# Retuning how many closing weight chunks each GEMM holds back and multiplies in one batch

A Trainium2 kernel in Tile, reviewed for correctness before it was run.

## The reference

~~~python
import math
import jax, jax.numpy as jnp
from jax import lax
import numpy as np
D_MODEL = 2048
BATCH = 1
SEQ = 256
DEPTH = 2
HEAD_DIM = 128
MIX_WIDTH = D_MODEL
N_HEADS_DIFF = MIX_WIDTH // 2 // HEAD_DIM
DIFF_QK_DIM = HEAD_DIM // 2
N_HEADS_SWA = MIX_WIDTH // 2 // HEAD_DIM
N_KV_SWA = N_HEADS_SWA // 4
WINDOW = 128
BLOCK = 128
D_FF = 4 * D_MODEL
ROPE_THETA = 10000.0
EPS = 1e-6
N_MOD = 6
DIFF_W = N_HEADS_DIFF * HEAD_DIM
SWA_Q_W = N_HEADS_SWA * HEAD_DIM
SWA_KV_W = N_KV_SWA * HEAD_DIM
IN_WIDTH = 3 * DIFF_W + SWA_Q_W + 2 * SWA_KV_W
kernel_name = "hymba_style_diffattn_swa_encoder"
def rmsnorm(x, g):
    xf = x.astype(jnp.float32)
    y = xf * lax.rsqrt(jnp.mean(xf * xf, axis=-1, keepdims=True) + EPS)
    return y.astype(x.dtype) * g
def rope_tables(positions, dim):
    inv = ROPE_THETA ** (-jnp.arange(0, dim, 2, dtype=jnp.float32) / dim)
    ang = positions.astype(jnp.float32)[..., None] * inv
    return jnp.cos(ang), jnp.sin(ang)
def apply_rope(x, cos, sin):
    shp = cos.shape[:2] + (1,) * (x.ndim - 3) + cos.shape[-1:]
    cos = cos.reshape(shp).astype(x.dtype)
    sin = sin.reshape(shp).astype(x.dtype)
    x1, x2 = jnp.split(x, 2, axis=-1)
    return jnp.concatenate([x1 * cos - x2 * sin, x2 * cos + x1 * sin], axis=-1)
def diff_attention(q, k, v, lam, lam_init, subln_g, cos, sin):
    b, s, h = q.shape[:3]
    nb = s // BLOCK
    q = apply_rope(q, cos, sin) * (DIFF_QK_DIM ** -0.5)
    k = apply_rope(k, cos, sin)
    qb = jnp.moveaxis(q.reshape(b, nb, BLOCK, h, 2, DIFF_QK_DIM), 1, 0)
    def one_block(qblk):
        logits = jnp.einsum('bqhmd,bkhmd->bhmqk', qblk, k).astype(jnp.float32)
        p = jax.nn.softmax(logits, axis=-1)
        w = (p[:, :, 0] - lam * p[:, :, 1]).astype(v.dtype)
        return jnp.einsum('bhqk,bkhd->bqhd', w, v)
    o = lax.map(one_block, qb)
    o = jnp.moveaxis(o, 0, 1).reshape(b, s, h, HEAD_DIM)
    o = rmsnorm(o, subln_g) * (1.0 - lam_init)
    return o.reshape(b, s, h * HEAD_DIM)
def window_gqa_sink(q, k, v, sink, cos, sin):
    b, s, h, d = q.shape
    g = k.shape[2]
    r = h // g
    nb = s // BLOCK
    q = apply_rope(q, cos, sin) * (d ** -0.5)
    k = apply_rope(k, cos, sin)
    qb = q.reshape(b, nb, BLOCK, g, r, d)
    def band(t):
        tp = jnp.pad(t, ((0, 0), (BLOCK, BLOCK), (0, 0), (0, 0))).reshape(b, nb + 2, BLOCK, g, d)
        return jnp.concatenate([tp[:, :-2], tp[:, 1:-1], tp[:, 2:]], axis=2)
    kb, vb = band(k), band(v)
    qi = jnp.arange(BLOCK)[:, None]
    kj = jnp.arange(3 * BLOCK)[None, :]
    rel = kj - BLOCK - qi
    kpos = jnp.arange(nb)[:, None, None] * BLOCK + kj[None] - BLOCK
    mask = (jnp.abs(rel)[None] <= WINDOW) & (kpos >= 0) & (kpos < s)
    logits = jnp.einsum('bnqgrd,bnkgd->bngrqk', qb, kb).astype(jnp.float32)
    logits = jnp.where(mask[None, :, None, None], logits, -jnp.inf)
    sink_l = sink.astype(jnp.float32).reshape(1, 1, g, r, 1, 1)
    m = jnp.maximum(logits.max(axis=-1, keepdims=True), sink_l)
    e = jnp.exp(logits - m)
    p = e / (e.sum(axis=-1, keepdims=True) + jnp.exp(sink_l - m))
    o = jnp.einsum('bngrqk,bnkgd->bnqgrd', p.astype(v.dtype), vb)
    return o.reshape(b, s, h * d)
def setup_inputs(seed: int = 0) -> dict:
    key = jax.random.key(seed)
    ks = jax.random.split(key, 16)
    nrm = jax.random.normal
    x = nrm(ks[0], (BATCH, SEQ, D_MODEL), jnp.float32)
    c = nrm(ks[1], (BATCH, D_MODEL), jnp.float32)
    offsets = jax.random.randint(ks[2], (BATCH, 1), 0, SEQ, dtype=jnp.int32)
    positions = (offsets + jnp.arange(SEQ, dtype=jnp.int32)[None, :]).astype(jnp.int32)
    ada_w = nrm(ks[3], (DEPTH, D_MODEL, N_MOD * D_MODEL), jnp.float32) * (0.5 * D_MODEL ** -0.5)
    ada_b = nrm(ks[4], (DEPTH, N_MOD * D_MODEL), jnp.float32) * 0.1
    norm_mix = 1.0 + 0.05 * nrm(ks[5], (DEPTH, D_MODEL), jnp.float32)
    w_in = nrm(ks[6], (DEPTH, D_MODEL, IN_WIDTH), jnp.float32) * (D_MODEL ** -0.5)
    diff_lambda = nrm(ks[7], (DEPTH, 4, DIFF_QK_DIM), jnp.float32) * 0.1
    diff_subln = 1.0 + 0.05 * nrm(ks[8], (DEPTH, HEAD_DIM), jnp.float32)
    swa_sink = nrm(ks[9], (DEPTH, N_HEADS_SWA), jnp.float32)
    w_out = nrm(ks[10], (DEPTH, MIX_WIDTH, D_MODEL), jnp.float32) * (MIX_WIDTH ** -0.5)
    norm_mlp = 1.0 + 0.05 * nrm(ks[11], (DEPTH, D_MODEL), jnp.float32)
    w_up = nrm(ks[12], (DEPTH, D_MODEL, D_FF), jnp.float32) * (D_MODEL ** -0.5)
    w_down = nrm(ks[13], (DEPTH, D_FF, D_MODEL), jnp.float32) * (D_FF ** -0.5)
    final_norm = 1.0 + 0.05 * nrm(ks[14], (D_MODEL,), jnp.float32)
    return {"x": x, "c": c, "positions": positions, "ada_w": ada_w, "ada_b": ada_b,
            "norm_mix": norm_mix, "w_in": w_in, "diff_lambda": diff_lambda,
            "diff_subln": diff_subln, "swa_sink": swa_sink, "w_out": w_out,
            "norm_mlp": norm_mlp, "w_up": w_up, "w_down": w_down, "final_norm": final_norm}
def reference(x, c, positions, ada_w, ada_b, norm_mix, w_in, diff_lambda, diff_subln,
              swa_sink, w_out, norm_mlp, w_up, w_down, final_norm):
    b, s, _ = x.shape
    cos_a, sin_a = rope_tables(positions, DIFF_QK_DIM)
    cos_b, sin_b = rope_tables(positions, HEAD_DIM)
    c_act = jax.nn.silu(c)
    splits = np.cumsum([DIFF_W, DIFF_W, DIFF_W, SWA_Q_W, SWA_KV_W]).tolist()
    for layer in range(DEPTH):
        mod = c_act @ ada_w[layer] + ada_b[layer]
        sh1, sc1, g1, sh2, sc2, g2 = [t[:, None, :] for t in jnp.split(mod, N_MOD, axis=-1)]
        h = rmsnorm(x, norm_mix[layer]) * (1.0 + sc1) + sh1
        proj = h @ w_in[layer]
        qa, ka, va, qb, kb, vb = jnp.split(proj, splits, axis=-1)
        qa = qa.reshape(b, s, N_HEADS_DIFF, 2, DIFF_QK_DIM)
        ka = ka.reshape(b, s, N_HEADS_DIFF, 2, DIFF_QK_DIM)
        va = va.reshape(b, s, N_HEADS_DIFF, HEAD_DIM)
        lam_init = 0.8 - 0.6 * math.exp(-0.3 * layer)
        lp = diff_lambda[layer].astype(jnp.float32)
        lam = jnp.exp(jnp.sum(lp[0] * lp[1])) - jnp.exp(jnp.sum(lp[2] * lp[3])) + lam_init
        out_a = diff_attention(qa, ka, va, lam, lam_init, diff_subln[layer], cos_a, sin_a)
        qb = qb.reshape(b, s, N_HEADS_SWA, HEAD_DIM)
        kb = kb.reshape(b, s, N_KV_SWA, HEAD_DIM)
        vb = vb.reshape(b, s, N_KV_SWA, HEAD_DIM)
        out_b = window_gqa_sink(qb, kb, vb, swa_sink[layer], cos_b, sin_b)
        mixed = jnp.concatenate([out_a, out_b], axis=-1) @ w_out[layer]
        x = x + g1 * mixed
        h2 = rmsnorm(x, norm_mlp[layer]) * (1.0 + sc2) + sh2
        x = x + g2 * (jnp.square(jax.nn.relu(h2 @ w_up[layer])) @ w_down[layer])
    return rmsnorm(x, final_norm)
_drawn_inputs = setup_inputs
def setup_inputs(seed=0):
    import zlib
    import numpy as np
    out = dict(_drawn_inputs(seed))
    spreads = {}
    factors = {'norm_mix': 5.131, 'diff_subln': 4.892, 'swa_sink': 8.0}
    for name, (base, spread) in spreads.items():
        noise = np.random.default_rng([zlib.crc32(name.encode()), seed]).standard_normal(out[name].shape)
        drawn = base * np.exp(spread * noise) if base else spread * noise
        out[name] = __import__('jax').numpy.asarray(drawn.astype(out[name].dtype))
    for name, factor in factors.items():
        out[name] = (out[name] * factor).astype(out[name].dtype)
    return out
~~~

## The kernel before

This version passed the check below.

~~~python
import math
from collections import deque
from contextlib import ExitStack, nullcontext
import numpy as np
import concourse.bass as bass
import concourse.tile as tile
from concourse import mybir
from concourse._compat import with_exitstack
F32 = mybir.dt.float32
F32R = mybir.dt.float32r
BF16 = mybir.dt.bfloat16
I32 = mybir.dt.int32
AF = mybir.ActivationFunctionType
ALU = mybir.AluOpType
AX = mybir.AxisListType.X
PSUM = bass.MemoryType.PSUM
P = 128
S = 256
D = 2048
DEPTH = 2
NCH = D // P
FF = 4 * D
EPS = 1e-6
QA, KA, VA, QB, KB, VB = 0, 1024, 2048, 3072, 4096, 4352
HEADS = 8
DQK = 64
PARTS = (4, 4)
HP = 2
V_DVE = {(1, 0), (1, 3)}
TAB = 0
KV_AT = (3, 3)
WHOLE = {(0, 0, 0)}
SLICES = {(0, 0): (256, 512, 512, 512, 256), (0, 3): (512,) * 4, (1, 0): (512,) * 4, (1, 3): (512,) * 4}
RAW = 1024
TAIL = 2
GIN = [2, 4, 4, 6]
GUP = [8, 8]
RAWB, WB = 6, 8
R0 = ([2.6, 1.4, 1.4, 0.8], 0.75, 1.0)
R1 = ([1.2, 0.2], 0.55, 0.65, 0.65)
R2, R3 = (0.75, 0.75, 0.75), (0.6, 0.6, 0.6, 0.6)
RATES = [dict(zip(("win", "qb", "wout"), R0)), R1, dict(zip(("win", "qb", "wout"), R2)), R3]
NEG = -1.0e30
_TWO_PI = 2.0 * math.pi
def _cw_parts():
    parts, rest = [], _TWO_PI
    for bits in (8, 8, 8):
        e = math.floor(math.log2(rest))
        q = 2.0 ** (e - bits + 1)
        p = math.floor(rest / q) * q
        parts.append(p)
        rest -= p
    parts.append(float(np.float32(rest)))
    return parts
def shape_constants():
    cst = np.zeros((P, 3 * P + 16), np.float32)
    i = np.arange(P)
    cst[:, :P] = np.eye(P, dtype=np.float32)
    q, k = i[:, None], i[None, :]
    cst[:, P : 2 * P] = np.where(k <= q, 0.0, NEG)
    cst[:, 2 * P : 3 * P] = np.where(k >= q, 0.0, NEG)
    inv_a = (10000.0 ** (-np.arange(0, 64, 2) / 64)).astype(np.float32)
    inv_b = (10000.0 ** (-np.arange(0, 128, 2) / 128)).astype(np.float32)
    cst[:, 3 * P + 0] = inv_a[i % 32]
    cst[:, 3 * P + 1] = inv_b[i % 64]
    cst[:, 3 * P + 2] = np.where(i % 64 < 32, -1.0, 1.0)
    cst[:, 3 * P + 3] = np.where(i < 64, -1.0, 1.0)
    return cst
@with_exitstack
def encoder_trunk(
    ctx: ExitStack,
    tc: tile.TileContext,
    x, c, positions, ada_w, ada_b, norm_mix, w_in, diff_lambda, diff_subln,
    swa_sink, w_out, norm_mlp, w_up, w_down, final_norm, consts, out,
):
    nc = tc.nc
    def pool(name, bufs=1, **kw):
        return ctx.enter_context(tc.tile_pool(name=name, bufs=bufs, **kw))
    cp = pool("cp")
    bp = pool("bp", 24)
    rawp = pool("rawp", RAWB)
    wp = pool("wp", WB)
    adp = pool("adp", 1)
    tp = pool("tp", 5)
    ep = pool("ep", 4)
    wtp = pool("wtp", 3)
    sp = pool("sp", 4)
    accp = pool("accp", 2, space=PSUM)
    msp = pool("msp", 2, space=PSUM)
    lgp = pool("lgp", 2, space=PSUM)
    uid = [0]
    def nm(s):
        uid[0] += 1
        return f"{s}_{uid[0]}"
    def tmp(shape=(P, 2, S), dt=F32):
        return tp.tile(list(shape), dt, tag="tmp", name=nm("tmp"))
    def bslot(dt=F32R):
        return bp.tile([P, 2, 2, S], dt, tag="b", name=nm("b"))
    def acc_bank():
        return accp.tile([P, 2, 2, S], F32, tag="acc", name=nm("acc"))
    def misc_bank():
        return msp.tile([P, 2, S], F32, tag="misc", name=nm("misc"))
    def small(n, tag):
        return sp.tile([P, n], F32, tag=tag, name=nm(tag))
    def const_tile(shape, name, dt=F32):
        return cp.tile(list(shape), dt, tag=name, name=name)
    def bc(ap):
        return ap.unsqueeze(1).broadcast_to([P, 2, S])
    nc.scalar.preload_act_table_set("natural_log_exp_and_others")
    NV = 2 * NCH + DEPTH
    def staged(n, dt=F32):
        return bslot(dt).rearrange("p a b c -> p (a b c)")[:, :n]
    cstage = staged(P)[:NV, :]
    nc.sync.dma_start(cstage[:NCH, :], c[0].rearrange("(r q) -> r q", q=P))
    nc.sync.dma_start(cstage[NCH : 2 * NCH, :], final_norm.rearrange("(r q) -> r q", q=P))
    nc.sync.dma_start(cstage[2 * NCH :, :], diff_subln)
    ident = const_tile([P, P], "ident")
    nc.sync.dma_start(ident, consts[:, :P])
    xin = []
    for t in range(2):
        for hf in range(4):
            if hf % 2 == 0:
                xs = staged(1024)
            r = xs[:, (hf % 2) * 512 : (hf % 2 + 1) * 512]
            nc.sync.dma_start(r, x[0, t * P : (t + 1) * P, hf * 512 : (hf + 1) * 512])
            xin.append(r)
    mean_d = const_tile([P, 1], "mean_d")
    nc.vector.memset(mean_d, 1.0 / D)
    mean_h = const_tile([P, 1], "mean_h")
    nc.vector.memset(mean_h, 1.0 / P)
    eps = const_tile([P, 1], "eps")
    nc.vector.memset(eps, EPS)
    c15 = const_tile([P, 1], "c15")
    nc.vector.memset(c15, 1.5)
    halfpi = const_tile([P, 1], "halfpi")
    nc.vector.memset(halfpi, 0.5 * math.pi)
    pv = misc_bank()
    nc.tensor.transpose(pv[:, 0, :NV], cstage, ident[:NV, :NV])
    cvec = const_tile([P, NV], "cvec")
    nc.vector.tensor_copy(cvec, pv[:, 0, :NV])
    fin_g = cvec[:, NCH : 2 * NCH]
    c_act = const_tile([P, NCH], "c_act")
    nc.scalar.activation(c_act, cvec[:, :NCH], AF.Exp, scale=-1.0)
    nc.vector.tensor_scalar_add(c_act, c_act, 1.0)
    nc.vector.reciprocal(c_act, c_act)
    nc.vector.tensor_mul(c_act, c_act, cvec[:, :NCH])
    mod = {}
    vecs = []
    def ada_job(l, sec, nsec, c0, width):
        nt = nsec * width // P
        aw = ada_w[l].rearrange("(k p) (s c) -> p k s c", p=P, s=6)
        acc = adp.tile([P, nsec * width], F32, tag="ada", name=nm("ada"))
        per = RAW // (nsec * width)
        for k0 in range(0, NCH, per):
            if k0:
                yield
            raw = rawp.tile([P, per, nsec * width], F32, tag="raw", name=nm("araw"))
            for s in range(nsec):
                nc.sync.dma_start(
                    raw[:, :, s * width : (s + 1) * width],
                    aw[:, k0 : k0 + per, sec + s, c0 : c0 + width])
            for j in range(per):
                cc = c_act[:, k0 + j : k0 + j + 1]
                if k0 + j == 0:
                    nc.vector.tensor_scalar_mul(acc, raw[:, j, :], cc)
                else:
                    nc.vector.scalar_tensor_tensor(
                        acc, raw[:, j, :], cc, acc, op0=ALU.mult, op1=ALU.add)
        m = cp.tile([P, nt], F32, tag="mod", name=nm("mod"), bufs=28)
        for t0 in range(0, nt, 4):
            pm = misc_bank().rearrange("p a b -> p (a b)")
            tn = min(4, nt - t0)
            for t in range(tn):
                nc.tensor.transpose(pm[:, t * P : (t + 1) * P], acc[:, (t0 + t) * P : (t0 + t + 1) * P], ident)
            for t in range(tn):
                nc.scalar.activation(pm[:, t * P : (t + 1) * P], pm[:, t * P : (t + 1) * P], AF.Copy,
                                     accum_out=m[:, t0 + t : t0 + t + 1])
        npc = width // P
        for s in range(nsec):
            ch0 = c0 // P
            mm = m[:, s * npc : (s + 1) * npc]
            b0 = (sec + s) * NCH + ch0
            nc.vector.tensor_add(mm, mm, vecs[l][:, b0 : b0 + npc])
            if sec + s in (1, 4):
                n0 = 96 + (0 if sec + s == 1 else NCH) + ch0
                nc.vector.scalar_tensor_tensor(
                    mm, mm, 1.0, vecs[l][:, n0 : n0 + npc], op0=ALU.add, op1=ALU.mult)
            for t in range(npc):
                mod[(l, sec + s, ch0 + t)] = mm[:, t : t + 1]
    queue = deque()
    credit = [0.0]
    cap = [None]
    def advance():
        try:
            next(queue[0])
        except StopIteration:
            queue.popleft()
    def feed(rate):
        credit[0] += rate
        while credit[0] >= 1.0:
            credit[0] -= 1.0
            if queue and (cap[0] is None or cap[0] not in mod):
                advance()
    def need(l, sec, chunk):
        while (l, sec, chunk) not in mod:
            advance()
        return mod[(l, sec, chunk)]
    for l in range(DEPTH):
        for sec in (0, 3):
            c0 = 0
            for width in SLICES[(l, sec)]:
                queue.append(ada_job(l, sec, 2, c0, width))
                c0 += width
            for c0 in range(0, D, 1024):
                queue.append(ada_job(l, sec + 2, 1, c0, 1024))
    feed(7.0)
    vstage = [staged(P) for l in range(DEPTH)]
    for l in range(DEPTH):
        nc.sync.dma_start(vstage[l][:96, :], ada_b[l].rearrange("(r q) -> r q", q=P))
        nc.sync.dma_start(vstage[l][96:112, :], norm_mix[l].rearrange("(r q) -> r q", q=P))
        nc.sync.dma_start(vstage[l][112:128, :], norm_mlp[l].rearrange("(r q) -> r q", q=P))
    pos_i = staged(S, I32)
    nc.sync.dma_start(pos_i, positions[0].partition_broadcast(P))
    rates = const_tile([P, 4], "rates")
    nc.sync.dma_start(rates, consts[:, 3 * P : 3 * P + 4])
    masks = staged(2 * P)
    nc.sync.dma_start(masks, consts[:, P : 3 * P])
    lamw = staged(DEPTH * 4 * DQK)
    nc.sync.dma_start(lamw, diff_lambda.rearrange("l f d -> (l f d)").partition_broadcast(P))
    lamw = lamw.rearrange("p (l f d) -> p l f d", l=DEPTH, f=4)
    sinks = const_tile([P, DEPTH * HEADS], "sinks")
    nc.sync.dma_start(sinks, swa_sink.rearrange("l h -> (l h)").partition_broadcast(P))
    for l in range(DEPTH):
        pv = misc_bank()
        nc.tensor.transpose(pv[:, 0, :P], vstage[l], ident)
        v = const_tile([P, P], f"vecs{l}")
        nc.vector.tensor_copy(v, pv[:, 0, :P])
        vecs.append(v)
    X = []
    for i in range(NCH // 2):
        pt = acc_bank()[:, 0]
        for j in range(2):
            for t in range(2):
                f0 = (2 * i + j) * P
                nc.tensor.transpose(
                    pt[:, j, t * P : (t + 1) * P], xin[4 * t + f0 // 512][:, f0 % 512 : f0 % 512 + P], ident)
        xt = const_tile([P, 2, S], f"x{i}")
        (nc.scalar.copy if i % 2 else nc.vector.tensor_copy)(xt, pt)
        X.append(xt)
    lam_init = [0.8 - 0.6 * math.exp(-0.3 * l) for l in range(DEPTH)]
    identb = const_tile([P, P], "identb", BF16)
    maskb = const_tile([P, 2 * P], "maskb", BF16)
    subln = const_tile([P, DEPTH], "subln")
    neglam = const_tile([P, DEPTH], "neglam")
    rot = {}
    def attention_tables():
        nc.vector.tensor_copy(identb, ident)
        nc.vector.tensor_copy(maskb, masks)
        for l in range(DEPTH):
            nc.vector.tensor_scalar_mul(
                subln[:, l : l + 1], cvec[:, 2 * NCH + l : 2 * NCH + l + 1], 1.0 - lam_init[l])
        for l in range(DEPTH):
            pr = tmp()
            sm = small(2, "lam")
            for i in range(2):
                nc.vector.tensor_mul(pr[:, i, :DQK], lamw[:, l, 2 * i, :], lamw[:, l, 2 * i + 1, :])
                nc.vector.tensor_reduce(sm[:, i : i + 1], pr[:, i, :DQK], axis=AX, op=ALU.add)
            nc.scalar.activation(sm, sm, AF.Exp)
            nc.vector.scalar_tensor_tensor(
                neglam[:, l : l + 1], sm[:, 1:2], -lam_init[l], sm[:, 0:1],
                op0=ALU.add, op1=ALU.subtract)
        posf = tmp()
        nc.vector.tensor_copy(posf[:, 0, :], pos_i)
        parts = _cw_parts()
        magic = 1.5 * 2.0 ** 23
        for which, col in (("a", 0), ("b", 1)):
            ang = tmp()
            kk = tmp()
            a, k = ang[:, 0, :], kk[:, 0, :]
            nc.vector.tensor_scalar_mul(a, posf[:, 0, :], rates[:, col : col + 1])
            nc.vector.tensor_scalar(k, a, 1.0 / _TWO_PI, magic, op0=ALU.mult, op1=ALU.add)
            nc.vector.tensor_scalar_add(k, k, -magic)
            for part in parts:
                nc.vector.scalar_tensor_tensor(a, k, -part, a, op0=ALU.mult, op1=ALU.add)
            nc.vector.tensor_scalar(a, a, math.pi * (1 - 2e-7), -math.pi * (1 - 2e-7), op0=ALU.min, op1=ALU.max)
            sin_t = const_tile([P, S], f"sin_{which}")
            cos_t = const_tile([P, S], f"cos_{which}")
            nc.scalar.activation(sin_t, a, AF.Sin)
            nc.scalar.activation(k, a, AF.Abs)
            last_sin = nc.scalar.activation(cos_t, k, AF.Sin, scale=-1.0, bias=halfpi)
            nc.vector.tensor_scalar_mul(sin_t, sin_t, rates[:, 2 + col : 3 + col])
            rot[which] = (cos_t, sin_t)
        with tc.issue_after(last_sin.ins):
            nc.scalar.preload_act_table_set("natural_log_exp_and_others")
    def split(raw, n):
        hi = wp.tile([P, n], F32R, tag="whl", name=nm("whi"))
        lo = wp.tile([P, n], F32R, tag="whl", name=nm("wlo"))
        nc.scalar.copy(hi, raw)
        nc.vector.tensor_tensor(lo, raw, hi.bitcast(F32), op=ALU.subtract)
        return hi, lo
    def part(hl, cols):
        return hl[0][:, cols], None if hl[1] is None else hl[1][:, cols]
    def mm3(o, lh, rh, first, last):
        (lhi, llo), (rhi, rlo) = lh, rh
        if llo is None:
            nc.tensor.matmul(o, lhsT=lhi, rhs=rhi, start=first, stop=last, skip_group_check=True)
            return
        nc.tensor.matmul(o, lhsT=lhi, rhs=rhi, start=first, stop=False, skip_group_check=True)
        nc.tensor.matmul(o, lhsT=lhi, rhs=rlo, start=False, stop=False, skip_group_check=True)
        nc.tensor.matmul(o, lhsT=llo, rhs=rhi, start=False, stop=last, skip_group_check=True)
    def gemm(w, c0, width, rows, acts, kind, rate, banks=None, begin=True, end=True):
        wv = w.rearrange("(k p) n -> p k n", p=P)
        if banks is None:
            banks = [acc_bank() for _ in range(1 if kind == "ft" else 2)]
            if kind == "ft":
                banks = [banks[0][:, 0], banks[0][:, 1]]
        per = min(max(RAW // width, 1), len(rows))
        n = len(rows)
        def emit(chunks):
            ops = []
            for ki, hi, lo in chunks:
                act, split_, aj = acts[ki]
                ops.append((begin and ki == 0, end and ki == n - 1, hi, lo, act, split_, aj))
            if kind == "f":
                for t in range(width // P):
                    fs = slice(t * P, (t + 1) * P)
                    bank = banks[t // 2][:, t % 2]
                    for first, last, hi, lo, act, split_, aj in ops:
                        if not split_:
                            nc.tensor.matmul(bank[:, 0, :], lhsT=hi[:, fs], rhs=act[:, aj, :],
                                             start=first, stop=last, skip_group_check=True)
                            continue
                        nc.tensor.matmul(bank, lhsT=hi[:, fs], rhs=act[:, :, aj, :],
                                         start=first, stop=False, skip_group_check=True)
                        nc.tensor.matmul(bank[:, 1, :], lhsT=lo[:, fs], rhs=act[:, 0, aj, :],
                                         start=False, stop=last, skip_group_check=True)
                return
            def two(act, split_, aj, cols):
                if not split_:
                    return act[:, aj, cols], None
                return act[:, 0, aj, cols], act[:, 1, aj, cols]
            if kind == "ft":
                for t in range(2):
                    for first, last, hi, lo, act, split_, aj in ops:
                        mm3(banks[0][:, t, :], part((hi, lo), slice(t * P, (t + 1) * P)),
                            two(act, split_, aj, slice(0, S)), first and t == 0, last and t == 1)
            for tt in range(2):
                ts = slice(tt * P, (tt + 1) * P)
                for hf in range(max(width // 512, 1)):
                    cs = slice(hf * 512, (hf + 1) * 512) if kind == "t" else slice(256, 512)
                    for first, last, hi, lo, act, split_, aj in ops:
                        a2 = two(act, split_, aj, ts)
                        if kind == "t":
                            o = banks[tt][:, hf].rearrange("p a b -> p (a b)")
                            mm3(o, a2, part((hi, lo), cs), first, last)
                        else:
                            mm3(banks[1][:, tt, :], a2, part((hi, lo), cs),
                                first and tt == 0, last and tt == 1)
        held = []
        for u in range(0, n, per):
            raw = rawp.tile([P, per, width], F32, tag="raw", name=nm("raw"))
            nc.sync.dma_start(raw, wv[:, rows[u] : rows[u] + per, c0 : c0 + width])
            if acts[u][1]:
                hl = split(raw.rearrange("p a b -> p (a b)"), per * width)
            for j in range(per):
                cs = slice(j * width, (j + 1) * width)
                if acts[u + j][1]:
                    held.append((u + j, hl[0][:, cs], hl[1][:, cs]))
                else:
                    held.append((u + j, raw[:, j, :], None))
            if n - TAIL < u + per < n:
                feed(rate * per * width / 1024)
                continue
            emit(held)
            held = []
            feed(rate * per * width / 1024)
        return banks
    def settle(banks, accs, last, halves=2):
        res = []
        for i, b in enumerate(banks):
            if accs is not None:
                t = tmp() if last else accs[i]
                nc.vector.tensor_add(t, b[:, :, 0, :], accs[i])
                if halves == 2:
                    nc.vector.tensor_add(t, t, b[:, :, 1, :])
            else:
                if last:
                    t = tmp()
                else:
                    if i % 2 == 0:
                        pair = bslot(F32)
                    t = pair[:, i % 2]
                nc.scalar.copy(t, b[:, :, 0, :])
                if halves == 2:
                    nc.vector.tensor_add(t, t, b[:, :, 1, :])
            res.append(t)
        return res
    def hilo(src):
        hl = bslot()
        nc.scalar.copy(hl[:, 0], src)
        nc.vector.tensor_tensor(hl[:, 1], src, hl[:, 0].bitcast(F32), op=ALU.subtract)
        return hl
    def rope(xs, which, r):
        cos_t, sin_t = rot[which]
        sw = tmp()
        step = 32 if which == "a" else 64
        for g in range(0, P, 2 * step):
            nc.scalar.copy(sw[g : g + step], xs[g + step : g + 2 * step])
            nc.scalar.copy(sw[g + step : g + 2 * step], xs[g : g + step])
        nc.vector.tensor_mul(sw, sw, bc(sin_t))
        nc.vector.tensor_mul(xs, xs, bc(cos_t))
        nc.vector.tensor_add(r, xs, sw)
        return r
    def rstd_of(ms, n):
        y, a = small(4, "ny")[:, :n], small(4, "na")[:, :n]
        nc.scalar.activation(a, ms, AF.Ln, bias=eps)
        nc.scalar.activation(y, a, AF.Exp, scale=-0.5)
        nc.vector.tensor_mul(a, y, y)
        nc.vector.scalar_tensor_tensor(a, ms, EPS, a, op0=ALU.add, op1=ALU.mult)
        nc.vector.tensor_scalar(a, a, -0.5, 1.5, op0=ALU.mult, op1=ALU.add)
        return y, a
    ssq = [None, None]
    def square_sum(i):
        n = NCH // 2
        sq = tmp() if i else bslot(F32)[:, 0]
        nc.scalar.activation(sq, X[i], AF.Square)
        if i == 0:
            ssq[1] = sq
        elif i < n // 2:
            nc.vector.tensor_add(ssq[1], ssq[1], sq)
        if i < n // 2 - 1:
            return
        if i == n // 2 - 1:
            ssq[0] = misc_bank()
            sq = ssq[1]
        for j in range(2):
            for t in range(2):
                nc.tensor.matmul(
                    ssq[0][:, 0, t : t + 1], lhsT=sq[:, j, t * P : (t + 1) * P], rhs=mean_d,
                    start=i == n // 2 - 1 and j + t == 0, stop=i == n - 1 and j + t == 2,
                    skip_group_check=True)
    def rstd_cols(ms):
        m, a, y, b = (small(2, f"n{i}") for i in range(4))
        nc.scalar.activation(m, ms, AF.Identity, bias=eps)
        nc.scalar.activation(a, m, AF.Ln)
        nc.scalar.activation(y, a, AF.Exp, scale=-0.5)
        nc.scalar.activation(a, y, AF.Square)
        for t in range(2):
            nc.scalar.activation(b[:, t : t + 1], a[:, t : t + 1], AF.Copy, scale=m[:, t : t + 1])
        nc.scalar.activation(b, b, AF.Identity, scale=-0.5, bias=c15)
        for t in range(2):
            nc.scalar.activation(a[:, t : t + 1], y[:, t : t + 1], AF.Copy, scale=b[:, t : t + 1])
        return a
    def spread(cols, n):
        pb = misc_bank().rearrange("p a b -> p (a b)")
        for t in range(n):
            nc.tensor.matmul(pb[:, t * P : (t + 1) * P],
                             lhsT=cols[:, t : t + 1].broadcast_to([P, P]), rhs=ident,
                             start=True, stop=True)
        return pb
    def rstd_cols_of_input():
        ms = small(8, "ms")
        for t in range(2):
            for hf in range(4):
                sq = tmp((P, 512))
                nc.scalar.activation(sq, xin[4 * t + hf], AF.Square,
                                     accum_out=ms[:, 4 * t + hf : 4 * t + hf + 1])
        m = small(2, "m")
        nc.vector.tensor_reduce(m, ms.rearrange("p (t f) -> p t f", t=2), axis=AX, op=ALU.add)
        nc.vector.tensor_scalar_mul(m, m, 1.0 / D)
        return rstd_cols(m)
    def norm_x(cols=None):
        pb = spread(rstd_cols(ssq[0][:, 0, :2]) if cols is None else cols, 2)
        r = bslot(F32)[:, 0, 0, :]
        nc.scalar.copy(r, pb[:, :S])
        return pb[:, :S], r
    def modulate(l, sec, i, rstd):
        cols = [(need(l, sec + 1, 2 * i + j), need(l, sec, 2 * i + j)) for j in range(2)]
        with tc.high_priority() if i < HP else nullcontext():
            return modulated(l, sec, i, rstd, cols)
    def modulated(l, sec, i, rstd, cols):
        whole = (l, sec, i) in WHOLE
        t = tmp()
        hl = bslot(F32 if whole else F32R)
        v = hl[:, 0] if whole else tmp()
        hi, lo = hl[:, 0], hl[:, 1]
        for j in range(2):
            G, sh = cols[j]
            if i == 0:
                nc.vector.tensor_mul(t[:, j, :], X[i][:, j, :], rstd[0])
            elif j == 0:
                nc.vector.tensor_mul(t, X[i], bc(rstd[1]))
            if not whole:
                nc.scalar.activation(hi[:, j, :], t[:, j, :], AF.Identity, scale=G, bias=sh)
            if (l, sec) in V_DVE:
                nc.vector.tensor_scalar(v[:, j, :], t[:, j, :], G, sh, op0=ALU.mult, op1=ALU.add)
            else:
                nc.scalar.activation(v[:, j, :], t[:, j, :], AF.Identity, scale=G, bias=sh)
            if i == 0 and not whole:
                nc.vector.tensor_tensor(lo[:, j, :], v[:, j, :], hi[:, j, :].bitcast(F32), op=ALU.subtract)
        if whole:
            return v, False
        if i:
            nc.vector.tensor_tensor(lo, v, hi.bitcast(F32), op=ALU.subtract)
        return hl, True
    def transposed(wt):
        pt = misc_bank()
        for qb in range(2):
            for kb in range(2):
                nc.tensor.transpose(
                    pt[:, kb, qb * P : (qb + 1) * P], wt[:, qb, kb * P : (kb + 1) * P], ident)
        wT = wtp.tile([P, 2, S], F32, tag="wT", name=nm("wT"))
        nc.scalar.copy(wT, pt)
        return wT
    def av(o, vtiles, col, wT, first, last):
        for kb in range(2):
            nc.tensor.matmul(o, lhsT=vtiles[kb][:, col : col + P], rhs=wT[:, kb, :],
                             start=first and kb == 0, stop=last and kb == 1, skip_group_check=True)
    def diff_pair(l, i, q, k, v):
        o = misc_bank()
        for t in range(2):
            head = 2 * i + t
            mx, s, r = small(4, "mx"), small(4, "s"), small(4, "r")
            es = []
            lgs = [lgp.tile([P, 2, S], F32, tag="lg", name=nm("lg")) for m in range(2)]
            for qb in range(2):
                qs = slice(qb * P, (qb + 1) * P)
                for m in range(2):
                    ps = slice(m * DQK, (m + 1) * DQK)
                    nc.tensor.matmul(lgs[m][:, qb, :], lhsT=q[ps, t, qs], rhs=k[ps, t, :],
                                     start=qb == 0, stop=qb == 1, skip_group_check=True)
            for m, lg in enumerate(lgs):
                nc.vector.tensor_reduce(mx[:, 2 * m : 2 * m + 2], lg, axis=AX, op=ALU.max)
                nc.vector.tensor_scalar_mul(mx[:, 2 * m : 2 * m + 2], mx[:, 2 * m : 2 * m + 2], -(DQK ** -0.5))
                e = ep.tile([P, 2, S], F32, tag="e", name=nm("e"))
                for qb in range(2):
                    z = 2 * m + qb
                    nc.scalar.activation(e[:, qb, :], lg[:, qb, :], AF.Exp, scale=DQK ** -0.5,
                                         bias=mx[:, z : z + 1], accum_out=s[:, z : z + 1])
                es.append(e)
            nc.vector.reciprocal(r, s)
            nc.vector.tensor_scalar_mul(r[:, 2:4], r[:, 2:4], neglam[:, l : l + 1])
            for qb in range(2):
                nc.scalar.activation(es[0][:, qb, :], es[0][:, qb, :], AF.Copy, scale=r[:, qb : qb + 1])
                nc.vector.scalar_tensor_tensor(
                    es[0][:, qb, :], es[1][:, qb, :], r[:, 2 + qb : 3 + qb], es[0][:, qb, :],
                    op0=ALU.mult, op1=ALU.add)
            wT = transposed(es[0])
            av(o[:, t, :], v[head // 4], (head % 4) * P, wT, t == 0, t == 1)
        of, sq = tmp((P, 2 * S)), tmp((P, 2 * S))
        o = o.rearrange("p a b -> p (a b)")
        nc.scalar.copy(of, o)
        nc.scalar.activation(sq, of, AF.Square)
        pm = misc_bank()
        for t in range(4):
            nc.tensor.matmul(pm[:, 0, t : t + 1], lhsT=sq[:, t * P : (t + 1) * P], rhs=mean_h,
                             start=True, stop=True)
        y, a = rstd_of(pm[:, 0, :4], 4)
        nc.vector.tensor_mul(y, y, a)
        pb = spread(y, 4)
        nc.vector.scalar_tensor_tensor(
            of, of, subln[:, l : l + 1], pb, op0=ALU.mult, op1=ALU.mult)
        return hilo(of.rearrange("p (a b) -> p a b", a=2))
    def swa_pair(l, i, q, k, v):
        g = i // 2
        scale = P ** -0.5
        o = misc_bank()
        for t in range(2):
            head = 2 * i + t
            sink = sinks[:, l * HEADS + head : l * HEADS + head + 1]
            mx, s, es = small(2, "mx"), small(2, "s"), small(2, "es")
            lg = lgp.tile([P, 2, S], F32, tag="lg", name=nm("lg"))
            for qb in range(2):
                qs = slice(qb * P, (qb + 1) * P)
                nc.tensor.matmul(lg[:, qb, :], lhsT=q[:, t, qs], rhs=k[:, g, :],
                                 start=qb == 0, stop=False, skip_group_check=True)
                kb = 1 - qb
                nc.tensor.matmul(lg[:, qb, kb * P : (kb + 1) * P], lhsT=identb,
                                 rhs=maskb[:, qb * P : (qb + 1) * P],
                                 start=False, stop=qb == 1, skip_group_check=True)
            nc.vector.tensor_reduce(mx, lg, axis=AX, op=ALU.max)
            nc.vector.tensor_scalar(mx, mx, scale, sink, op0=ALU.mult, op1=ALU.max)
            nc.vector.tensor_scalar_mul(mx, mx, -1.0)
            e = ep.tile([P, 2, S], F32, tag="e", name=nm("e"))
            for qb in range(2):
                nc.scalar.activation(e[:, qb, :], lg[:, qb, :], AF.Exp, scale=scale,
                                     bias=mx[:, qb : qb + 1], accum_out=s[:, qb : qb + 1])
            nc.scalar.activation(es, mx, AF.Exp, bias=sink)
            nc.vector.tensor_add(s, s, es)
            nc.vector.reciprocal(s, s)
            for qb in range(2):
                nc.vector.tensor_scalar_mul(e[:, qb, :], e[:, qb, :], s[:, qb : qb + 1])
            wT = transposed(e)
            av(o[:, t, :], v, g * P, wT, t == 0, t == 1)
        return hilo(o)
    def chunks_of(pairs):
        return [(hl, True, j) for hl in pairs for j in range(2)]
    def grouped_gemm(w, blocks, groups, get_act, rate, capped=None):
        accs = [None] * len(blocks)
        k0 = 0
        for gi, gn in enumerate(groups):
            last = gi == len(groups) - 1
            if capped is not None:
                cap[0] = None if last else (*capped, k0 + gn + groups[gi + 1] - 1)
            rows = list(range(k0, k0 + gn))
            acts = [get_act(kk) for kk in rows]
            k0 += gn
            halves = 2 if any(a[1] for a in acts) else 1
            for bi, (c0, width, kind, finish) in enumerate(blocks):
                r = rate[gi] if isinstance(rate, (list, tuple)) else rate
                if kind == "ft" and len(groups) > 1:
                    accs[bi] = accs[bi] or [
                        lgp.tile([P, 2, S], F32, tag="lg", name=nm("kv")) for _ in range(2)]
                    gemm(w, c0, width, rows, acts, kind, r, accs[bi], gi == 0, last)
                    if last:
                        finish(accs[bi], None)
                    continue
                banks = gemm(w, c0, width, rows, acts, kind, r)
                if last:
                    finish(banks, accs[bi])
                elif kind == "t":
                    accs[bi] = settle_t(banks, accs[bi])
                else:
                    accs[bi] = settle(banks, accs[bi], False, halves)
    def settle_t(banks, accs):
        res = []
        for i, b in enumerate(banks):
            if accs is None:
                a = bslot(F32)
                nc.scalar.copy(a, b)
            else:
                a = accs[i]
                for hf in range(2):
                    nc.vector.tensor_add(a[:, hf], b[:, hf], a[:, hf])
            res.append(a)
        return res
    def residual(banks, l, sec, i0, final):
        for b, bank in enumerate(banks):
            g = [need(l, sec, 2 * (i0 + b) + j) for j in range(2)]
            with tc.high_priority() if final else nullcontext():
                x = X[i0 + b]
                for j in range(2):
                    for hf in range(2):
                        nc.vector.scalar_tensor_tensor(
                            x[:, j, :], bank[:, j, hf, :], g[j], x[:, j, :], op0=ALU.mult, op1=ALU.add)
                if final:
                    square_sum(i0 + b)
    def mixer(l, groups, sliced):
        with tc.high_priority():
            rstd = norm_x(rstd_cols_of_input() if l == 0 else None)
        hc = {}
        def get_h(kk):
            i = kk // 2
            if i not in hc:
                hc[i] = modulate(l, 0, i, rstd)
                if l == 0 and i == TAB:
                    attention_tables()
            return (*hc[i], kk % 2)
        qkv = {}
        def fin_kv(banks, accs):
            pair = bslot(F32)
            t = tmp()
            nc.scalar.copy(t, banks[0])
            qkv["kb"] = rope(t, "b", pair[:, 0])
            nc.scalar.copy(pair[:, 1], banks[1])
            qkv["vb"] = [pair[:, 1, tt, :] for tt in range(2)]
        def fin_rot(name, which, half):
            def f(banks, accs):
                pair = bslot(F32)
                done = qkv.setdefault(name, [])
                for i, t in enumerate(settle(banks, accs, True)):
                    done.append(rope(t, which, pair[:, i]))
                for i in range(2 * half, 2 * half + 2):
                    if name == "qa":
                        mixed.append(diff_pair(l, i, qkv["qa"][i], qkv["ka"][i], qkv["va"]))
                    elif name == "qb":
                        mixed.append(swa_pair(l, i, qkv["qb"][i], qkv["kb"], qkv["vb"]))
            return f
        def fin_va(banks, accs):
            fl = []
            for i, b in enumerate(banks):
                if accs is None:
                    t = bslot(F32)
                    nc.scalar.copy(t, b)
                else:
                    t = accs[i]
                    for hf in range(2):
                        nc.vector.tensor_add(t[:, hf], b[:, hf], t[:, hf])
                fl.append(t.rearrange("p a b c -> p a (b c)"))
            qkv["va"] = [[fl[tt][:, hf] for tt in range(2)] for hf in range(2)]
        mixed = []
        blocks = [
            (KA, 512, "f", fin_rot("ka", "a", 0)),
            (KA + 512, 512, "f", fin_rot("ka", "a", 1)),
            (VA, 1024, "t", fin_va),
            (QA, 512, "f", fin_rot("qa", "a", 0)),
            (QA + 512, 512, "f", fin_rot("qa", "a", 1)),
        ]
        late = [(KB, 512, "ft", fin_kv), (QB, 512, "f", fin_rot("qb", "b", 0)),
                (QB + 512, 512, "f", fin_rot("qb", "b", 1))]
        if KV_AT[l] >= 0:
            blocks.insert(KV_AT[l], late[0])
        grouped_gemm(w_in[l], blocks, groups, get_h, sliced["win"], (l, 1))
        if KV_AT[l] >= 0:
            late.pop(0)
        grouped_gemm(w_in[l], late, [NCH], get_h, sliced["qb"])
        for part in range(2):
            acts = chunks_of(mixed[4 * part : 4 * part + 4])
            rows = list(range(8 * part, 8 * part + 8))
            for nb in range(4):
                banks = gemm(w_out[l], nb * 512, 512, rows, acts, "f", sliced["wout"])
                residual(banks, l, 2, nb * 2, part == 1)
    def mlp(l, groups, rates):
        with tc.high_priority():
            rstd = norm_x()
        hc = {}
        def get_h(kk):
            i = kk // 2
            if i not in hc:
                hc[i] = modulate(l, 3, i, rstd)
            return (*hc[i], kk % 2)
        u = []
        def fin_up(banks, accs):
            for bi, b in enumerate(banks):
                r = tmp()
                if accs is None:
                    nc.scalar.copy(r, b[:, :, 0, :])
                else:
                    nc.vector.tensor_add(r, b[:, :, 0, :], accs[bi])
                nc.vector.tensor_add(r, r, b[:, :, 1, :])
                nc.scalar.activation(r, r, AF.Relu)
                nc.scalar.activation(r, r, AF.Square)
                u.append(hilo(r))
        def up(ncols, c0, groups, rate):
            grouped_gemm(w_up[l], [(c0 + j, 512, "f", fin_up) for j in range(0, ncols, 512)],
                         groups, get_h, rate, (l, 4))
        def down(k0, n, rate, final):
            acts = chunks_of(u[k0 // 2 : (k0 + n) // 2])
            rows = list(range(k0, k0 + n))
            for nb in range(4):
                banks = gemm(w_down[l], nb * 512, 512, rows, acts, "f", rate)
                residual(banks, l, 5, nb * 2, final)
        b0 = 0
        for pi, nb in enumerate(PARTS):
            up(nb * 1024, b0 * 1024, groups if pi == 0 else [NCH], rates[min(2 * pi, 2)])
            down(b0 * 8, nb * 8, rates[min(2 * pi + 1, 3)], pi == len(PARTS) - 1)
            b0 += nb
    mixer(0, GIN, RATES[0])
    mlp(0, GUP, RATES[1])
    mixer(1, [NCH], RATES[2])
    mlp(1, [NCH], RATES[3])
    with tc.high_priority():
        rfin = rstd_cols(ssq[0][:, 0, :2])
    for i in range(NCH // 2):
        for j in range(2):
            ch = 2 * i + j
            if ch % 2:
                nc.vector.tensor_scalar_mul(X[i][:, j, :], X[i][:, j, :], fin_g[:, ch : ch + 1])
            else:
                nc.scalar.mul(X[i][:, j, :], X[i][:, j, :], fin_g[:, ch : ch + 1])
    for t in range(2):
        tk = slice(t * P, (t + 1) * P)
        r = rfin[:, t : t + 1]
        for b in range(4):
            po = acc_bank()[:, 0].rearrange("p a b -> p (a b)")
            for j in range(4):
                ch = 4 * b + j
                nc.tensor.transpose(po[:, j * P : (j + 1) * P], X[ch // 2][:, ch % 2, tk], ident)
            ot = tmp((P, 512))
            if b % 2:
                nc.scalar.activation(ot, po, AF.Copy, scale=r)
            else:
                nc.vector.tensor_scalar_mul(ot, po, r)
            nc.sync.dma_start(out[0, tk, b * 512 : (b + 1) * 512], ot)
_INS = ["x", "c", "positions", "ada_w", "ada_b", "norm_mix", "w_in", "diff_lambda",
        "diff_subln", "swa_sink", "w_out", "norm_mlp", "w_up", "w_down", "final_norm"]
def kernel(**inputs):
    import concourse.bacc as bacc
    from concourse.bass_utils import run_bass_kernel_spmd
    nc = bacc.Bacc("TRN2", target_bir_lowering=False, num_devices=1)
    arrays, args = {}, []
    for name in _INS + ["consts"]:
        a = shape_constants() if name == "consts" else np.ascontiguousarray(inputs[name])
        arrays[f"in_{name}_dram"] = a
        args.append(nc.dram_tensor(f"in_{name}_dram", a.shape, mybir.dt.from_np(a.dtype),
                                   kind="ExternalInput").ap())
    args.append(nc.dram_tensor("out_0_dram", (1, S, D), F32, kind="ExternalOutput").ap())
    with tile.TileContext(nc) as tc:
        encoder_trunk(tc, *args)
    r = run_bass_kernel_spmd(nc, [arrays], core_ids=[0])
    return r.results[0]["out_0_dram"]
~~~

## The change

Each GEMM streams weight chunks through a raw tile, splits them into high and low float32r parts, and multiplies them as they arrive. The last few chunks are held and emitted together with the output bank as the outer loop, so that an early bank finishes its sum and can be evacuated while later banks still multiply. The change raises `TAIL` from 2 to 6, so the 512-wide blocks, which carry two chunks per unit and held nothing before, also get a batched tail of up to three units. The 1024-wide value block gets a tail of up to six units.

~~~diff
--- before.py
+++ after.py
@@ -31,9 +31,9 @@
 KV_AT = (3, 3)
 WHOLE = {(0, 0, 0)}
 SLICES = {(0, 0): (256, 512, 512, 512, 256), (0, 3): (512,) * 4, (1, 0): (512,) * 4, (1, 3): (512,) * 4}
 RAW = 1024
-TAIL = 2
+TAIL = 6
 GIN = [2, 4, 4, 6]
 GUP = [8, 8]
 RAWB, WB = 6, 8
 R0 = ([2.6, 1.4, 1.4, 0.8], 0.75, 1.0)
~~~

## The check

The check is the build for the chip, then a run in the instruction-level simulator with its race detector on. The run must end, and the outputs must be finite and agree with the reference within bounds. The ways it can end:

A. it passes
B. a data race: two accesses to the same memory (SBUF, PSUM or DRAM) that nothing orders, a PSUM bank conflict among them
C. a semaphore race: a wait that different increments can meet, or an increment or clear that is not ordered with a wait and can change what the wait sees
D. deadlock or hang: instructions wait on each other for ever, whether the build finds the cycle, the simulator stops, or the run times out
E. NaN or inf turns up in an output or on the way
F. wrong values: finite, but they differ from the reference by more than the check allows
G. a read of memory that was never written or still holds another tile's data, or an access out of bounds
H. the build refuses the kernel: no space, an operand or instruction that the hardware rules do not allow, or a check of the builder such as low-precision accumulation
I. the chip stops the program with an error

## The review, before the run

`TAIL` is read only in `if n - TAIL < u + per < n:`. The risk lies in what stays alive between a `split` and the delayed `emit(held)`.

**Held units**
- Width 512, `per` = 2. For n = 16 the units ending at 12 and 14 wait for 16. For n = 8 the units ending at 4 and 6 wait. For n = 6 those ending at 2 and 4 wait. For n = 4 one waits, and for n = 2 none.
- The maximum is three units, which is six `whl` tiles against `WB` = 8. This covers kinds "f" and "ft".
- Width 1024 is used only by VA, kind "t", `per` = 1. For n = 4, four units need eight tiles, exactly the pool. For n = 6 (last group of layer 0) and n = 16 (layer 1), six units are held, which is twelve `whl` tiles against eight slots.

**The doubtful place: VA with twelve tiles in eight slots**
- The split of held unit 4 cannot get a slot until a tile of unit 0 is released. Every matmul that reads unit 0 is traced after all six splits.
- In strict trace order on PE this would be a cycle. Output (tt 0, hf 0) would wait at unit 4, while unit 0 is still needed by the other three outputs.
- Tile reorders ready work, so the question is whether those reads are ready. `o = banks[tt][:, hf]` gives four outputs of 2 KiB each, each in its own PSUM bank.
- Accumulation order binds only matmuls of the same bank. Units 0 to 3 can therefore run on all four outputs: 4 × 4 × 3 = 48 matmuls that need only the eight tiles already written.
- Those matmuls release all eight slots. Units 4 and 5 are then split, and the remaining 24 matmuls follow.
- Both `acc` slots must be free for this. They belong to the preceding KA block, whose `settle` and `rope` need no `whl` tile from VA.
- The raws of units 4 and 5 stay in `rawp` while they wait. Units 0 to 3 already have their data, so no cycle closes through `rawp`.
- The ada jobs run by `feed` use `raw`, `ada`, `misc` and `mod`, never `whl`.

**"ft", where bank order does bind**
- `banks[0][:, t, :]` puts both values of t in one bank, so all t = 0 operations precede t = 1 and reordering would not help.
- Only six tiles are needed, so it fits without reordering.
- The single start, `first and t == 0`, still precedes every write of t = 1. Bits cleared over the bank make the first t = 1 write overwrite, as the Trainium skill's PSUM page states.

**Unsplit chunks**
- Only chunks 0 and 1 of layer 0 keep the raw tile as operand.
- The VA group with n = 2 holds two raws of six, as it did with `TAIL` = 2. In the n = 16 `late` blocks those chunks are outside the tail.

**Feeding and need**
- `feed` is called once per unit on both paths with the same amount, so the queue state at every `need` is unchanged.
- First-write order within `b`, `tmp`, `misc` and `acc` is unchanged too.

**Flags and numerics**
- `begin and ki == 0` and `end and ki == n - 1` travel with the chunk. Each bank still sums in ascending ki, so the results match the earlier version.
- `held` is always empty at the end, because u + per = n fails the strict inequality.
- The slices of `hl` are bound before the next unit rebinds the name.

**Races, space and reads**
- No pool or tile shape changes, so SBUF and PSUM sizes stand.
- Each held operand keeps its slot until its last matmul, and Tile generates the waits. No new unwritten read appears.

The least trusted place is the VA tail with n = 6 and n = 16. It is oversubscribed in trace order and is live only because PE work on separate banks can go ahead of the stalled output.

A 0.68, B 0.01, C 0.01, D 0.26, E 0.005, F 0.01, G 0.01, H 0.01, I 0.005
Forecast: A

## The result

The version deadlocked.

~~~text
DeadlockException: Deadlock detected!
Tile whi_337_1747 (needed by I-1749, InstTensorCopy from kernel.py::298) is waiting for a slot of tag 'whl' of pool 'wp' (bufs=8); all of that tag's slots are held by whi_322_1714, whi_325_1720, whi_329_1729, whi_333_1738, wlo_323_1715, wlo_326_1721, wlo_330_1730, wlo_334_1739.
Tile araw_363_1953 (needed by I-1954, InstDMACopy from kernel.py::159) is waiting for a slot of tag 'raw' of pool 'rawp' (bufs=6); all of that tag's slots are held by raw_336_1745, raw_340_1754, raw_343_1836, raw_347_1845, raw_351_1854, raw_360_1947.
If the tiles on a line above must be live at the same time, raise bufs= for their tag or give some of them another tag.
  line 788, in kernel: with tile.TileContext(nc) as tc:
~~~

## Why

**The fault.** With `TAIL = 6`, one VA tail needs more `whl` tiles than the pool has. VA is the only block 1024 wide, so `per` = 1 and each unit's `split` writes one `whi` and one `wlo`. The test `if n - TAIL < u + per < n:` becomes 0 < u + 1 < 6 for n = 6. Units 0 to 4 are held, and `emit(held)` runs only after unit 5 is split. Six units need twelve tiles, against `WB` = 8.

**Which block stopped.** The counter in the names identifies it.
- Six splits follow one another as `whi` 322, 325, 329, 333, 337 and, after raw_340, 341. At most one other name lies between units. A new GEMM of kind "f" would put two `acc` names there, so no such block starts inside the run.
- The single extra names are ada raws from `feed`. They come as 0, 1, 1, 1, 1, 0, which fits the rate 0.8 of the last layer 0 group, where `GIN` gives 6.
- raw_343, raw_347 and raw_351, the last three units before 354, are the three KB units (n = 6, `per` = 2), and the six units before them are VA's.
- 354 to 359 are one ada raw, three tiles of `fin_kv` and `rope`, and two `acc` banks. raw_360 opens the first QA block.
- So whi_337 is the `hi` of VA unit 4. The eight holders are exactly the pairs of units 0 to 3.

**Order of events.** In code order the splits of units 0 to 3 (holders) come first, then the split of unit 4 (waiter), then unit 5, then every matmul of this VA group.
- The copy into whi_337 waits for a release. A release needs all readers of a held tile. For unit 0 those are the matmuls of four outputs, and `for tt`/`for hf` is outside `for first, last, hi, lo, act, split_, aj in ops:`.
- In code order the first output's unit 4 matmuls, which read whi_337, come before the second output's unit 0 matmuls, which must run before unit 0 is released. With that order kept, the cycle is closed.

**The second line of the message** follows from the first.
- Tiles of one tag are first written in code order, so the splits of raw_336, 340, 343, 347, 351 and 360 queue behind whi_337.
- Those six raws fill `RAWB` = 6. araw_363, requested after all of them by the `feed` following the first QA unit, finds no slot.
- VA's matmuls do not need it.

**A control inside this build.** The two groups with n = 4 hold four units, exactly eight tiles, in the same loop. The build got past them to whi_337.

**Repair.** None is shown. `TAIL = 2` is the version that passed. The longest tail that fits by this count is `TAIL = 4` (not run). VA then batches at most four units, eight tiles, at n = 4, 6 and 16. With `TAIL = 6` the layer 1 VA (n = 16) would also batch six units; the build did not get that far.

Raising `bufs`, as the message suggests, here `WB` to 12, adds 16 KiB per partition. By rough count the pools already take about 204 KiB, and the Trainium skill's SBUF page gives about 208 usable, so it probably does not fit (not run). Raising `RAWB` leaves the first wait standing. The 512-wide blocks hold at most six `whl` tiles and play no part in the first wait.

**Not settled.** The message prints no matmul. It does not say which of them had been placed, nor why the matmuls of units 0 to 3 on the other outputs did not all go ahead. It names no waiting `acc` tile, so nothing printed points to PSUM space.

## On a chip

Nothing reaches the chip, because the build raises the exception. If the same code order were emitted with waits for the slots, it would probably hang: the Trainium skill's TensorE page says matmuls run in program order, so the first output's unit 4 matmul would block the later reads that free its operand's slot. That is inference, not run.

## The review in hindsight

The review found the exact place, counted twelve `whl` tiles against eight slots, and saw that trace order closes a cycle. It then chose A.

The step that went wrong is "Units 0 to 3 can therefore run on all four outputs", followed by "Those matmuls release all eight slots." It showed that no accumulation dependency forbids those 48 matmuls. It then assumed that the scheduler would pull them ahead of the stalled first output. No line of `emit` interleaves the outputs: the loops put the output outside and the unit inside.

With `WB` = 8 and two tiles per unit, the batch fits without that assumption only up to four units. That count was reason to weigh D above A.

The counts for "ft" and the 512-wide blocks hold. The claim that no cycle closes through `rawp` also stands, since the raw wait is a consequence.

## What to carry to other kernels

When a change delays the consumers of a pooled tile, count the tiles written before the first delayed consumer in code order, at the widest block and longest group, and compare that with `bufs`. If the count exceeds the pool, do not rely on the scheduler to pull later consumers forward: independent PSUM banks did not save this build. A constant shared by blocks of different widths must be checked against each one, since here the 512-wide blocks fitted and the 1024-wide block did not.
